# A change to a kernel

A Trainium2 kernel in Tile. Each change is traced through the code before it is run; then its result is given, and at the end why.

## The inputs

From the reference program:

~~~python
D_MODEL = 1024
BATCH = 1
SEQ = 512
DEPTH = 2
GRID_W = 64
CTX_LEN = 256
EPS = 1e-6
N_MOD = 6
HEAD_DIM = 64
N_Q_HEADS = D_MODEL // 128
N_KV_HEADS = N_Q_HEADS // 4
Q_GROUP = N_Q_HEADS // N_KV_HEADS
Q_W = N_Q_HEADS * HEAD_DIM
KV_W = N_KV_HEADS * HEAD_DIM
Q_BLOCK = 128
ROPE_THETA = 10000.0
ROPE_AXIS_DIM = HEAD_DIM // 2
ROPE_FREQS = ROPE_AXIS_DIM // 2
GMLP_CHUNK = 128
GMLP_GROUPS = 4
GMLP_WIDTH = D_MODEL // 2
GMLP_GROUP_W = GMLP_WIDTH // GMLP_GROUPS
GLA_HEADS = 4
GLA_QK_W = D_MODEL // 4
GLA_V_W = D_MODEL // 2
GLA_DK = GLA_QK_W // GLA_HEADS
GLA_DV = GLA_V_W // GLA_HEADS
GLA_RANK = 16
GLA_TAU = 16.0
GLA_CHUNK = 64
FFN_HIDDEN = 128 * ((8 * D_MODEL // 3 + 127) // 128)
CONV_WIDTH = 3
IN_SPLITS = (GMLP_WIDTH, GMLP_WIDTH, Q_W, KV_W, KV_W, GLA_QK_W, GLA_QK_W, GLA_V_W, GLA_RANK, GLA_RANK, GLA_V_W, D_MODEL, D_MODEL, D_MODEL)
IN_WIDTH = sum(IN_SPLITS)
kernel_name = "hybrid_gated_branch_diffusion_block"
~~~

The reference program's inputs, by name, type and shape:

~~~text
x: float32 [1, 512, 1024]
c: float32 [1, 1024]
ctx: float32 [1, 256, 1024]
c_ctx: float32 [1024]
w_ada: float32 [2, 1024, 6144]
b_ada: float32 [2, 6144]
norm1_g: float32 [2, 1024]
norm2_g: float32 [2, 1024]
w_in: float32 [2, 1024, 6432]
q_norm_g: float32 [2, 64]
k_norm_g: float32 [2, 64]
gmlp_norm_g: float32 [2, 512]
w_spatial: float32 [2, 4, 128, 128]
b_spatial: float32 [2, 4, 128]
w_alpha2: float32 [2, 2, 16, 256]
b_alpha: float32 [2, 2, 256]
gla_norm_g: float32 [2, 512]
w_br_a: float32 [2, 512, 1024]
w_br_b: float32 [2, 512, 1024]
w_br_c: float32 [2, 512, 1024]
w_out: float32 [2, 1024, 1024]
w_ffn_up: float32 [2, 1024, 5632]
conv_w: float32 [2, 3, 5632]
conv_b: float32 [2, 5632]
w_ffn_down: float32 [2, 2816, 1024]
final_norm_g: float32 [1024]
~~~

## The kernel

This version passes the check below.

~~~python
import math
from contextlib import ExitStack
import numpy as np
import concourse.bass as bass
import concourse.tile as tile
from concourse import mybir
from concourse._compat import with_exitstack
F32 = mybir.dt.float32
F32R = mybir.dt.float32r
I32 = mybir.dt.int32
AF = mybir.ActivationFunctionType
ALU = mybir.AluOpType
PSUM = bass.MemoryType.PSUM
P = 128
D = 1024
KT = 8
TX = 512
TC = 256
TA = TX + TC
EPS = 1e-6
HID = 2816
NH = HID // P
GELU_C = 0.7978845608028654
GELU_A = 0.044715
RS2 = 0.7071067811865476
SWAP = [(i + 16) % 32 for i in range(32)]
C_N1, C_N2, C_BADA, C_QG, C_QGP, C_KG, C_KGP, C_GMG, C_BAL, C_GLG, C_CW, C_CB = (
    0, 8, 16, 64, 65, 66, 67, 68, 72, 76, 80, 80 + 132)
C_LAYER = 80 + 132 + 44
C_FNG = 2 * C_LAYER
C_EPS = C_FNG + 8
C_EPS4 = C_EPS + 1
NCV = C_EPS + 2
FB_W = (416, 512, 256)
@with_exitstack
def hybrid_kernel(ctx: ExitStack, tc: tile.TileContext, A: dict, out: bass.AP):
    nc = tc.nc
    V, S, G, TE = nc.vector, nc.scalar, nc.gpsimd, nc.tensor
    cnt = [0]
    ph = ["init"]
    pace = [None, None]
    def opened(name, bufs=1, **kw):
        cm = tc.tile_pool(name=name, bufs=bufs, **kw)
        return cm, cm.__enter__()
    def close(cm):
        cm.__exit__(None, None, None)
    def T(pl, shape, tag, dt=F32, bufs=None):
        cnt[0] += 1
        return pl.tile(shape, dt, tag=tag, name=f"{ph[0]}__{tag}_{cnt[0]}", **({} if bufs is None else {"bufs": bufs}))
    cp = ctx.enter_context(tc.tile_pool(name="const", bufs=1))
    wp = ctx.enter_context(tc.tile_pool(name="w", bufs=1))
    tp = ctx.enter_context(tc.tile_pool(name="tmp", bufs=1))
    hp = ctx.enter_context(tc.tile_pool(name="h", bufs=1))
    def tmp(w=TA, dt=F32):
        return T(tp, [P, w], "t", dt, bufs=4)
    def ftmp(w=TA, dt=F32):
        return T(tp, [P, w], "f", dt, bufs=2)
    ident = T(cp, [P, P], "ident")
    G.dma_start(out=ident, in_=A["ident"])
    cv = T(cp, [P, NCV], "cv")
    G.dma_start(out=cv, in_=A["cvec"])
    ones = T(cp, [P, 3, P], "ones")
    G.dma_start(out=ones, in_=A["ones"])
    mods = [T(cp, [P, 48, 2], f"mods{l}") for l in range(2)]
    amod = T(cp, [P, 8, 2], "amod")
    def wload(src, n=D):
        raw = T(wp, [P, D], "wr", bufs=4)
        nc.sync.dma_start(out=raw[:, :n], in_=src)
        return raw
    def ada_load(pl, src, nb):
        w = T(pl, [P, D], "wa", bufs=nb)
        nc.sync.dma_start(out=w, in_=src)
        return w
    def ada_tile(pl, cond, l, j, nb=2):
        w = ada_load(pl, A["w_ada"][l, j], nb)
        for i in range(2):
            junk = T(pl, [P, D], "junk", dt=mybir.dt.bfloat16, bufs=1)
            V.scalar_tensor_tensor(junk, w, 1.0, cond[:, i, :], ALU.mult, ALU.mult, accum_out=mods[l][:, j, i:i + 1])
    def ada(pl, cond, l, chunks, nb=2):
        for ch in chunks:
            for kt in range(KT):
                old, ph[0] = ph[0], f"ada{l}"
                with tc.issue_after(pace[0].ins):
                    ada_tile(pl, cond, l, ch * 8 + kt, nb)
                    if kt == KT - 1:
                        ada_bias(l, ch)
                ph[0] = old
                yield
    def first_mod(psf, k):
        raw = ada_load(condp, A["w_ada0"][k], 6)
        ps = T(psf, [P, 512], "fb")
        for q in range(KT):
            TE.matmul(out=ps[0:2, 0:P], lhsT=condT[:, 0, q, :], rhs=raw[:, q * P:(q + 1) * P],
                      start=(q == 0), stop=(q == KT - 1))
        b = C_BADA
        m = mods[0]
        with ExitStack() if k == 0 else tc.issue_after(pace[0].ins):
            ada_tile(condp, cond, 0, 8 + k, 6)
        S.activation(m[:, 8 + k, :], m[:, 8 + k, :], AF.Identity, bias=cv[:, b + 8 + k:b + 9 + k])
        V.scalar_tensor_tensor(amod[:, k, :], m[:, 8 + k, :], 1.0, cv[:, C_N1 + k:C_N1 + k + 1].to_broadcast([P, 2]),
                               ALU.add, ALU.mult)
        shr = T(xin, [2, P], "shr", bufs=2)
        S.copy(out=shr, in_=ps[0:2, 0:P])
        yield
        TE.transpose(ps[:, 256:258], shr, ident[0:2, 0:2])
        S.activation(m[:, k, :], ps[:, 256:258], AF.Identity, bias=cv[:, b + k:b + k + 1])
        yield
    def ada_bias(l, ch):
        c0 = l * C_LAYER + C_BADA + ch * 8
        m = mods[l][:, ch * 8:ch * 8 + 8, :]
        V.tensor_tensor(out=m, in0=m, in1=cv[:, c0:c0 + 8].unsqueeze(2).to_broadcast([P, 8, 2]), op=ALU.add)
    def drain(gen, n=None):
        while n is None or n > 0:
            if next(gen, "end") == "end":
                return
            if n is not None:
                n -= 1
    def ranges(W):
        return [(0, 0, TX)] if W == TX else [(0, 0, TX), (1, TX, TA)]
    def colmm(ps, lhsT, rhs, W):
        for _, a, b in ranges(W):
            TE.matmul(out=ps[:, a:b], lhsT=lhsT, rhs=rhs[:, a:b], start=True, stop=True)
    def rstd_of(ps, n):
        y0 = tmp()
        S.activation(y0[:, :n], ps, AF.Abs_reciprocal_sqrt, bias=cv[:, C_EPS:C_EPS + 1])
        y2 = tmp()
        S.activation(y2[:, :n], y0[:, :n], AF.Square, scale=RS2)
        V.scalar_tensor_tensor(y2[:, :n], ps, EPS, y2[:, :n], ALU.add, ALU.mult)
        V.scalar_tensor_tensor(y0[:, :n], y2[:, :n], 1.5, y0[:, :n], ALU.subtract, ALU.mult, reverse0=True)
        return y0
    def acc_sq(ss, first, x):
        n = x.shape[-1]
        if first:
            S.activation(ss[:, :n], x, AF.Square)
        else:
            sq = tmp()
            S.activation(sq[:, :n], x, AF.Square)
            V.tensor_tensor(out=ss[:, :n], in0=ss[:, :n], in1=sq[:, :n], op=ALU.add)
    def norm_r(ss, n, psb, tag):
        ps = T(psb, [P, 512], tag)
        TE.matmul(out=ps[:, :n], lhsT=ones[:, 0, :], rhs=ss[:, :n], start=True, stop=True)
        return rstd_of(ps[:, :n], n)
    def htiles():
        return ([T(hp, [P, TA], "hh", F32R, bufs=8) for _ in range(KT)],
                [T(hp, [P, TA], "hl", F32R, bufs=8) for _ in range(KT)])
    def set_amod(l, gcol, scale_ch):
        c = l * C_LAYER + gcol
        V.scalar_tensor_tensor(amod, mods[l][:, scale_ch * 8:scale_ch * 8 + 8, :], 1.0,
                               cv[:, c:c + 8].unsqueeze(2).to_broadcast([P, 8, 2]), ALU.add, ALU.mult)
    def h_tile(l, x, k, rg, r, shift_ch, h):
        i, a, b = rg
        n = b - a
        t = tmp()
        sh = mods[l][:, shift_ch * 8 + k, i:i + 1]
        hi, lo = h[0][k][:, a:b], h[1][k][:, a:b]
        V.scalar_tensor_tensor(t[:, :n], x[:, a:b], amod[:, k, i:i + 1], r[:, :n], ALU.mult, ALU.mult)
        S.activation(hi, t[:, :n], AF.Identity, bias=sh)
        return V.scalar_tensor_tensor(lo, t[:, :n], sh, hi.bitcast(F32), ALU.add, ALU.subtract)
    def split(hi, lo, src):
        S.copy(out=hi, in_=src)
        return V.tensor_tensor(out=lo, in0=src, in1=hi.bitcast(F32), op=ALU.subtract)
    def wsplit(raw, n):
        wh = T(wp, [P, 512], "wh", F32R, bufs=4)
        wl = T(wp, [P, 512], "wl", F32R, bufs=4)
        pace[1] = split(wh[:, :n], wl[:, :n], raw)
        return wh, wl
    def wsplits(raw, K, keep=None):
        if keep is not None:
            hi, lo = [T(*keep[:3], F32R, bufs=keep[3])[:, :K * P] for _ in range(2)]
            cuts = [(a, min(a + 512, K * P)) for a in range(0, K * P, 512)]
            for a, b in cuts:
                split(hi[:, a:b], lo[:, a:b], raw[:, a:b])
            return [(hi[:, a:b], lo[:, a:b]) for a, b in cuts]
        return [wsplit(raw[:, k0 * P:min(k0 + 4, K) * P], min(4, K - k0) * P) for k0 in range(0, K, 4)]
    def mm3(ps, w, k, K, hi, lo, rg):
        c = (k % 4) * P
        a_h, a_l = w[k // 4][0][:, c:c + P], w[k // 4][1][:, c:c + P]
        f, e = (k == 0), (k == K - 1)
        for _, a, b in rg:
            TE.matmul(out=ps[:, a:b], lhsT=a_h, rhs=hi[k][:, a:b], start=f, stop=False)
            TE.matmul(out=ps[:, a:b], lhsT=a_h, rhs=lo[k][:, a:b], start=False, stop=False)
        for _, a, b in rg:
            TE.matmul(out=ps[:, a:b], lhsT=a_l, rhs=hi[k][:, a:b], start=False, stop=e)
    def mtile_g(psb, raw, K, hi, lo, rg):
        ps = T(psb, [P, 1024], "big")
        if isinstance(rg, int):
            rg = ranges(rg)
        w = wsplits(raw, K)
        for k in range(K):
            mm3(ps, w, k, K, hi, lo, rg)
            if k % 2 == 1 and k < K - 1:
                yield
        return ps
    def mtile(*a):
        g = mtile_g(*a)
        while True:
            try:
                next(g)
            except StopIteration as e:
                return e.value
    def gelu2(dst, ps, t):
        S.activation(t, ps, AF.Square)
        V.scalar_tensor_tensor(t, t, 1.0 / GELU_A, ps, ALU.add, ALU.mult)
        S.activation(t, t, AF.Tanh, scale=GELU_C * GELU_A)
        V.scalar_tensor_tensor(dst, t, 1.0, ps, ALU.add, ALU.mult)
    spill, xsp = A["spill"], A["xsp"]
    ph[0] = "start"
    cond_cm, condp = opened("cond0")
    x_cm, xin = opened("xin")
    condT = T(xin, [P, 2, KT, 2], "condT")
    nc.sync.dma_start(out=condT[:, 0], in_=A["condT"])
    xres = []
    for k in range(KT):
        t = T(xin, [P, TA], "xin", bufs=8)
        nc.sync.dma_start(out=t, in_=A["xc"][:, k, :])
        xres.append(t)
    S.activation(condT[:, 1], condT[:, 0], AF.Tanh, scale=0.5)
    warm = T(xin, [P, 2], "warm")
    S.activation(warm, condT[:, 1, 0, :], AF.Abs_reciprocal_sqrt)
    V.scalar_tensor_tensor(condT[:, 0], condT[:, 1], 1.0, condT[:, 0], ALU.add, ALU.mult)
    V.tensor_scalar(out=condT[:, 0], in0=condT[:, 0], scalar1=0.5, scalar2=None, op0=ALU.mult)
    h = htiles()
    psf_cm, psf = opened("psf0", bufs=8, space=PSUM)
    ss = T(xin, [P, TA], "ss")
    for k in range(KT):
        acc_sq(ss, k == 0, xres[k])
    cond = T(condp, [P, 2, D], "cond")
    onef = T(xin, [P, P], "onef")
    G.memset(onef, 1.0)
    for i in range(2):
        for q0 in (0, 4):
            pc = T(psf, [P, 512], "fb")
            for q in range(q0, q0 + 4):
                dg = T(xin, [P, P], "dg", bufs=8)
                V.tensor_scalar(out=dg, in0=ident, scalar1=condT[:, 0, q, i:i + 1], scalar2=None, op0=ALU.mult)
                TE.matmul(out=pc[:, (q - q0) * P:(q - q0 + 1) * P], lhsT=onef, rhs=dg, start=True, stop=True)
            S.copy(out=cond[:, i, q0 * P:(q0 + 4) * P], in_=pc)
    rr = []
    for l in range(2):
        W = TA if l == 0 else TX
        ntx = 6 if l == 0 else 4
        lc = l * C_LAYER
        hh, hl = h
        ph[0] = f"L{l}fb"
        def h_next(k, rg):
            return h_tile(l, xres[k], k, rg, rr[rg[0]], 0, h)
        vs_cm, vsp = opened("vst%d" % l, side="right")
        vst = [T(vsp, [P, 256], "vst", F32R, bufs=6) for _ in range(6)]
        qgs = T(vsp, [P, 2], "qgs")
        gv_cm, gvp = opened("gv%d" % l, side="right")
        gv = [T(gvp, [P, 512], "gv", bufs=6) for _ in range(6)]
        atok = [T(gvp, [P, 32], "atok", bufs=6) for _ in range(6)]
        al_cm, alp = opened("al%d" % l, side="right")
        wsp = T(alp, [P, 4, P], "wsp")
        bsp = T(alp, [P, 4, P], "bsp")
        v2 = [T(alp, [P, 512], "v2", bufs=6) for _ in range(ntx)]
        ssv = T(alp, [P, 24], "ssv")
        def v_part(tok):
            t = tmp()
            gelu2(v2[tok], v2[tok], t[:, :512])
            for g in range(4):
                j = ftmp()
                S.activation(j[:, :P], v2[tok][:, g * P:(g + 1) * P], AF.Square,
                             accum_out=ssv[:, tok * 4 + g:tok * 4 + g + 1])
        if l == 1:
            psf_cm, psf = opened("psf1", bufs=8, space=PSUM)
        order = (0, 1, 2) if l == 0 else (1, 0, 2)
        for gi in order:
            n = FB_W[gi]
            toks = range(ntx if gi == 1 else 6)
            begin = gi == order[0]
            if begin and l == 0:
                ada0 = ada(condp, cond, 0, (2,), 6)
                fm = [first_mod(psf, k) for k in range(KT)]
                rr = [norm_r(ss[:, a:b], b - a, psf, "fb") for i, a, b in ranges(TA)]
                next(fm[0])
                next(fm[0])
            if gi == 2:
                for tk in toks:
                    a, b = tk * P, (tk + 1) * P
                    ps = T(psf, [P, 512], "fb")[:, :n]
                    for k in range(KT):
                        wh, wl = [w_[:, (k % 2) * n:(k % 2 + 1) * n] for w_ in w[k // 2]]
                        TE.matmul(out=ps, lhsT=hh[k][:, a:b], rhs=wh, start=(k == 0), stop=False)
                        TE.matmul(out=ps, lhsT=hh[k][:, a:b], rhs=wl, start=False, stop=False)
                        TE.matmul(out=ps, lhsT=hl[k][:, a:b], rhs=wh, start=False, stop=(k == 7))
                    if tk % 2:
                        S.copy(out=gv[tk][:, 256:512], in_=ps)
                    else:
                        V.tensor_copy(out=gv[tk][:, 256:512], in_=ps)
                continue
            pss = [T(psf, [P, 512], "fb")[:, :n] for _ in toks]
            for k in range(KT):
                if k % 2 == 0:
                    raw = wload(A["w_fb%d" % gi][l, :, k * n:(k + 2) * n], 2 * n)
                wh, wl = wsplit(raw[:, (k % 2) * n:(k % 2 + 1) * n], n)
                if begin and l == 0:
                    for rg in ranges(W):
                        pace[0] = h_next(k, rg)
                    for k_ in ((1, 2, 1) if k == 0 else (k + 2, k + 1)):
                        if k_ < KT:
                            next(fm[k_])
                elif gi == 0 and l == 1:
                    h_next(k, (1, TX, TA))
                if begin and l == 1 and k == 4:
                    rr.append(norm_r(sss[1], TC, psf, "fb"))
                for tk in toks:
                    a, b = tk * P, (tk + 1) * P
                    TE.matmul(out=pss[tk], lhsT=hh[k][:, a:b], rhs=wh[:, :n], start=(k == 0), stop=False)
                    TE.matmul(out=pss[tk], lhsT=hh[k][:, a:b], rhs=wl[:, :n], start=False, stop=False)
                    TE.matmul(out=pss[tk], lhsT=hl[k][:, a:b], rhs=wh[:, :n], start=False, stop=(k == 7))
                pace[0] = pace[1]
                if l == 0 and gi == 1:
                    drain(ada0, 1)
                if l == 1 and k % 2 == 0:
                    drain(ada1, 1)
            if begin:
                with tc.issue_after(pace[1].ins):
                    V.tensor_scalar(out=qgs, in0=cv[:, lc + C_QG:lc + C_QG + 2], scalar1=0.125, scalar2=None,
                                    op0=ALU.mult)
                nc.sync.dma_start(out=wsp, in_=A["wsp"][l])
                nc.sync.dma_start(out=bsp, in_=A["bsp"][l])
                if l == 0:
                    nc.sync.dma_start(out=A["csp"], in_=cond[0:1])
            if gi == 0:
                close(x_cm)
            if order.index(gi) == 1:
                w = []
                for k in range(0, KT, 4):
                    w += wsplits(wload(A["w_fb2"][l, :, k * FB_W[2]:(k + 4) * FB_W[2]]), KT)
            for tk in toks:
                ps = pss[tk]
                if gi == 0:
                    S.copy(out=atok[tk], in_=ps[:, 128:160])
                    v4 = vst[tk].rearrange("p (a b) -> p a b", b=64)
                    src = ps[:, 0:128].rearrange("p (a b) -> p a b", b=64)
                    split(v4[:, 0:4:3, :], v4[:, 1:3, :], src)
                    V.tensor_copy(out=gv[tk][:, 0:256], in_=ps[:, 160:416])
                elif tk % 2:
                    S.copy(out=v2[tk], in_=ps)
                else:
                    V.tensor_copy(out=v2[tk], in_=ps)
        for tk in range(ntx):
            v_part(tk)
        close(psf_cm)
        if l == 0:
            close(cond_cm)
        psb_cm, psb = opened("psb%d" % l, bufs=3, space=PSUM)
        psm_cm, psm = opened("psm%d" % l, bufs=2, space=PSUM)
        yp_cm, yp = opened("y%d" % l)
        def ytile():
            return T(yp, [P, W], "y", F32R, bufs=12), T(yp, [P, W], "y", F32R, bufs=12)
        ph[0] = f"L{l}gla"
        yc_h, yc_l = [], []
        gla_cm, gp = opened("gla%d" % l)
        a1T = T(gp, [32, TA], "a1T")
        w2 = T(gp, [32, 4, P], "w2")
        G.dma_start(out=w2, in_=A["w2"][l])
        amask = T(gp, [P, 2, P], "amask", I32)
        G.dma_start(out=amask, in_=A["amask"])
        smask = T(gp, [P, TA], "smask", mybir.dt.bfloat16)
        G.memset(smask, 1.0)
        G.memset(smask[:, ::64], 0.0)
        at = T(psb, [P, 1024], "big")
        for tk in range(6):
            TE.transpose(at[0:32, tk * P:(tk + 1) * P], atok[tk], ident)
        S.copy(out=a1T, in_=at[0:32, :TA])
        def gla_decay(pair):
            ep, em, dcs = [], [], []
            for hd in (2 * pair, 2 * pair + 1):
                pz = T(psb, [P, 1024], "big")
                colmm(pz, w2[:, hd, :], a1T, TA)
                ba = cv[:, lc + C_BAL + hd:lc + C_BAL + hd + 1]
                e_ = T(gp, [P, TA], "E+", bufs=3)
                z_ = T(gp, [P, TA], "E-", bufs=3)
                S.activation(e_, pz[:, :TA], AF.Abs, bias=ba)
                V.tensor_scalar(out=z_, in0=pz[:, :TA], scalar1=ba, scalar2=0.0, op0=ALU.add, op1=ALU.min)
                S.activation(e_, e_, AF.Exp, scale=-1.0)
                ep.append(e_)
                em.append(z_)
            for z_, e_ in zip(em, ep):
                S.activation(e_, e_, AF.Ln, bias=1.0)
            for z_, e_ in zip(em, ep):
                V.tensor_tensor(out=z_, in0=z_, in1=e_, op=ALU.subtract)
                V.tensor_tensor_scan(z_[0:64], smask[0:64], z_[0:64], 0.0, ALU.mult, ALU.add)
                V.tensor_tensor_scan(z_[64:128, ::-1], smask[64:128], z_[64:128, ::-1], 0.0, ALU.mult, ALU.add)
                S.activation(e_, z_, AF.Exp, scale=1.0 / 16)
                S.activation(z_, z_, AF.Exp, scale=-1.0 / 16)
                dec = T(gp, [P, 12], "dec", bufs=4)
                e3 = e_.rearrange("p (c j) -> p c j", j=64)
                V.tensor_copy(out=dec[0:64], in_=e3[0:64, :, 63])
                V.tensor_copy(out=dec[64:128], in_=e3[64:128, :, 0])
                dcs.append(dec)
            return ep, em, dcs
        first = gla_decay(0)
        ph[0] = f"L{l}gmlp"
        rv = T(alp, [P, 24], "rv")
        rw = T(alp, [P, 24], "rw")
        n4 = ntx * 4
        V.tensor_scalar(out=ssv[:, :n4], in0=ssv[:, :n4], scalar1=1.0 / P, scalar2=4 * EPS, op0=ALU.mult, op1=ALU.add)
        S.activation(rv[:, :n4], ssv[:, :n4], AF.Abs_reciprocal_sqrt)
        S.activation(rw[:, :n4], rv[:, :n4], AF.Square, scale=RS2)
        V.tensor_tensor(out=rw[:, :n4], in0=rw[:, :n4], in1=ssv[:, :n4], op=ALU.mult)
        V.scalar_tensor_tensor(rv[:, :n4], rw[:, :n4], 1.5, rv[:, :n4], ALU.subtract, ALU.mult, reverse0=True)
        for tk in range(ntx):
            V.tensor_tensor(out=v2[tk].rearrange("p (g c) -> p g c", c=P), in0=v2[tk].rearrange("p (g c) -> p g c", c=P),
                            in1=rv[:, tk * 4:tk * 4 + 4].unsqueeze(2).to_broadcast([P, 4, P]), op=ALU.mult)
        ya_h, ya_l = [], []
        def gmlp_u(g):
            pu = mtile(psb, wload(A["w_u"][l, g]), KT, hh, hl, W)
            u2 = tmp()
            t = tmp()
            gelu2(u2[:, :W], pu[:, :W], t[:, :W])
            return u2
        def gmlp_f(g, u2):
            pf = T(psb, [P, 1024], "big")
            for tk in range(ntx):
                TE.matmul(out=pf[:, tk * P:(tk + 1) * P], lhsT=v2[tk][:, g * P:(g + 1) * P], rhs=wsp[:, g, :],
                          start=True, stop=True)
            f = ftmp()
            V.scalar_tensor_tensor(f[:, :W].rearrange("p (n i) -> p n i", i=P), pf[:, :W].rearrange("p (n i) -> p n i", i=P),
                                   cv[:, lc + C_GMG + g:lc + C_GMG + g + 1],
                                   bsp[:, g, :].unsqueeze(1).to_broadcast([P, ntx, P]), ALU.mult, ALU.add)
            V.scalar_tensor_tensor(f[:, :W], f[:, :W], 0.5, u2[:, :W], ALU.mult, ALU.mult)
            hi, lo = ytile()
            split(hi, lo, f[:, :W])
            ya_h.append(hi)
            ya_l.append(lo)
        prev = None
        for g in range(4):
            u2 = gmlp_u(g)
            if prev is not None:
                gmlp_f(g - 1, prev)
            prev = u2
        gmlp_f(3, prev)
        close(al_cm)
        def merge(name, step, gate, yh, yl, mo):
            for m in range(8):
                old, ph[0] = ph[0], f"L{l}{name}"
                pg = yield from mtile_g(psb, wload(A["w_g"][l, gate * 8 + m]), KT, hh, hl, W)
                ph[0] = f"L{l}{name}"
                th = ftmp()
                S.activation(th[:, :W], pg[:, :W], AF.Tanh, scale=0.5)
                ph[0] = old
                yield
                old, ph[0] = ph[0], f"L{l}{name}"
                if m % 2 == 0:
                    raw = wload(A["w_br"][l, gate * 4 + m // 2])
                if len(mo) > 3:
                    drain(*mo[3])
                py = mtile(psb, raw[:, (m % 2) * 512:(m % 2 + 1) * 512], 4, yh, yl, W)
                pace[0] = V.scalar_tensor_tensor(th[:, :W], th[:, :W], 1.0, py[:, :W], ALU.add, ALU.mult)
                if step > 0:
                    pv = T(mo[0], [P, W], "pv", bufs=1)
                    nc.sync.dma_start(out=pv[:, :W], in_=spill[m, :, :W])
                    V.tensor_tensor(out=th[:, :W], in0=th[:, :W], in1=pv[:, :W], op=ALU.add)
                if step < 2:
                    nc.sync.dma_start(out=spill[m, :, :W], in_=th[:, :W])
                else:
                    hi = T(mo[0], [P, W], "m", F32R, bufs=16)
                    lo = T(mo[0], [P, W], "m", F32R, bufs=16)
                    S.activation(hi, th[:, :W], AF.Identity, scale=0.5)
                    V.scalar_tensor_tensor(lo, th[:, :W], 0.5, hi.bitcast(F32), ALU.mult, ALU.subtract)
                    mo[1].append(hi)
                    mo[2].append(lo)
                ph[0] = old
                yield
        fill = merge("mga", 0, 0, ya_h, ya_l, () if l == 0 else (None, None, None, (ada1, 1)))
        ph[0] = f"L{l}gla"
        gb_cm, gb = opened("glb%d" % l, side="right")
        zb = []
        for i in range(2):
            z = T(gb, [P, 4, P], f"zb{i}")
            G.memset(z, 0.0)
            zb.append(z)
        def gla_pair(pair, dk):
            ep, em, dcs = dk
            pq = mtile(psb, wload(A["w_gq"][l, pair]), KT, hh, hl, W)
            qin, kin = ep, em
            for i in range(2):
                for d in range(2):
                    q_ = ep[i][d * 64:d * 64 + 64, :W]
                    V.scalar_tensor_tensor(q_, pq[i * 64:i * 64 + 64, :W], 0.125, q_, ALU.mult, ALU.mult)
            pk = mtile(psb, wload(A["w_gk"][l, pair]), KT, hh, hl, TA)
            kst = []
            for i in range(2):
                for d in range(2):
                    k_ = em[i][d * 64:d * 64 + 64]
                    V.tensor_tensor(out=k_, in0=pk[i * 64:i * 64 + 64, :TA], in1=k_, op=ALU.mult)
                ks = tmp()
                V.tensor_tensor(out=ks.rearrange("p (c j) -> p c j", j=64),
                                in0=kin[i].rearrange("p (c j) -> p c j", j=64),
                                in1=dcs[i].unsqueeze(2).to_broadcast([P, 12, 64]), op=ALU.mult)
                kst.append(ks)
            yield
            kt_, sl, am_ = [], [], [[], []]
            def attend(i):
                for t0, t1 in ((0, 4), (4, 6))[:len(ranges(W))]:
                    n_ = t1 - t0
                    for d in range(2):
                        pa = T(psm, [P, 512], "sm")
                        for tk in range(t0, t1):
                            a, b = tk * P, (tk + 1) * P
                            TE.matmul(out=pa[:, (tk - t0) * P:(tk - t0 + 1) * P],
                                      lhsT=kin[i][d * 64:d * 64 + 64, a:b], rhs=qin[i][d * 64:d * 64 + 64, a:b],
                                      start=True, stop=True)
                        V.copy_predicated(zb[d][:, :n_, :], amask[:, d, :].unsqueeze(1).to_broadcast([P, n_, P]),
                                          pa[:, :n_ * P].rearrange("p (t i) -> p t i", i=P))
                    am = T(gb, [P, n_, P], f"am{t0}", bufs=2)
                    V.tensor_tensor(out=am, in0=zb[0][:, :n_, :], in1=zb[1][:, :n_, :], op=ALU.add)
                    am_[i] += [am[:, j, :] for j in range(n_)]
            for i in range(2):
                pt = T(psb, [P, 1024], "big")
                for tk in range(6):
                    TE.transpose(pt[:, tk * P:(tk + 1) * P], kst[i][:, tk * P:(tk + 1) * P], ident)
                ktok = T(gb, [P, TA], "ktok", bufs=2)
                S.copy(out=ktok, in_=pt[:, :TA])
                kt_.append(ktok)
                sall = T(gb, [P, 12, P], "sall", bufs=2)
                G.memset(sall[0:64, 8, :], 0.0)
                G.memset(sall[64:128, 11, :], 0.0)
                sl.append(sall)
            attend(0)
            yield
            def useg(i, cs_):
                ho = (2 * pair + i) * P
                pu = []
                for par in range(2):
                    pb = T(psm, [P, 512], "sm")
                    for n_, c in enumerate(cs_[par::2]):
                        TE.matmul(out=pb[:, n_ * P:(n_ + 1) * P],
                                  lhsT=kt_[i][par * 64:par * 64 + 64, (c // 2) * P:(c // 2 + 1) * P],
                                  rhs=gv[c // 2][par * 64:par * 64 + 64, ho:ho + P], start=True, stop=True)
                    pu.append(pb)
                return pu
            def step(i, pu, c0, r0, c, cn):
                n_ = (c - c0) // 2
                V.scalar_tensor_tensor(sl[i][r0:r0 + 64, cn, :], sl[i][r0:r0 + 64, c, :], dcs[i][r0:r0 + 64, c:c + 1],
                                       pu[c % 2][r0:r0 + 64, n_ * P:(n_ + 1) * P], ALU.mult, ALU.add)
            def ctx_states(i):
                pu = useg(i, [8, 9, 10, 11])
                for c, cn, c_, cn_ in ((8, 9, 11, 10), (9, 10, 10, 9), (10, 11, 9, 8), (11, 0, 8, 7)):
                    step(i, pu, 8, 0, c, cn)
                    step(i, pu, 8, 64, c_, cn_)
            def x_states(i):
                pu = useg(i, list(range(8)))
                for j in range(7):
                    step(i, pu, 0, 0, j, j + 1)
                    step(i, pu, 0, 64, 7 - j, 6 - j)
            def outp(i):
                hd = 2 * pair + i
                ho = hd * P
                po = T(psb, [P, 1024], "big")
                for tk in range(ntx):
                    TE.matmul(out=po[:, tk * P:(tk + 1) * P], lhsT=gv[tk][:, ho:ho + P], rhs=am_[i][tk],
                              start=True, stop=False)
                    for cc in range(2):
                        c = 2 * tk + cc
                        TE.matmul(out=po[:, c * 64:c * 64 + 64], lhsT=sl[i][:, c, :],
                                  rhs=qin[i][:, c * 64:c * 64 + 64], start=False, stop=(cc == 1))
                sq = tmp()
                S.activation(sq[:, :W], po[:, :W], AF.Square)
                o_s = qin[i]
                V.tensor_scalar(out=o_s[:, :W], in0=po[:, :W], scalar1=cv[:, lc + C_GLG + hd:lc + C_GLG + hd + 1],
                                scalar2=None, op0=ALU.mult)
                return sq
            def onorm(i, sq):
                p2 = T(psb, [P, 1024], "big")
                colmm(p2, ones[:, 2, :], sq, W)
                r = rstd_of(p2[:, :W], W)
                V.tensor_tensor(out=qin[i][:, :W], in0=qin[i][:, :W], in1=r[:, :W], op=ALU.mult)
            def ogate(i):
                hd = 2 * pair + i
                pr = mtile(psb, wload(A["w_r"][l, hd]), KT, hh, hl, W)
                o_s, th = qin[i], kin[i]
                S.activation(th[:, :W], pr[:, :W], AF.Tanh, scale=0.5)
                V.scalar_tensor_tensor(th[:, :W], th[:, :W], 1.0, pr[:, :W], ALU.add, ALU.mult)
                V.scalar_tensor_tensor(o_s[:, :W], o_s[:, :W], 0.5, th[:, :W], ALU.mult, ALU.mult)
                hi, lo = ytile()
                split(hi, lo, o_s[:, :W])
                yc_h.append(hi)
                yc_l.append(lo)
            ctx_states(0)
            yield
            attend(1)
            x_states(0)
            yield
            ctx_states(1)
            yield
            sq0 = outp(0)
            x_states(1)
            yield
            sq1 = outp(1)
            onorm(0, sq0)
            yield
            onorm(1, sq1)
            ogate(0)
            ogate(1)
        for pair in range(2):
            dk = first if pair == 0 else gla_decay(1)
            if pair == 1:
                drain(fill, 3)
            for _ in gla_pair(pair, dk):
                drain(fill, 3)
        drain(fill)
        close(gla_cm)
        close(gb_cm)
        close(gv_cm)
        ph[0] = f"L{l}att"
        yb_h, yb_l = [], []
        att_cm, ap = opened("att%d" % l)
        pre_cm, pp = opened("attp%d" % l)
        cs = T(pp, [P, 2, TX], "cs")
        nc.sync.dma_start(out=cs, in_=A["cs"])
        def qk_rope(ps, W_, g, gp_):
            sq = tmp()
            S.activation(sq[:, :W_], ps[:, :W_], AF.Square)
            sh = tmp()
            V.stream_shuffle(sh[:, :TX], ps[:, :TX], SWAP)
            qn = T(pp, [P, TA], "qn", bufs=2)
            V.scalar_tensor_tensor(qn[:, :TX], ps[:, :TX], g, cs[:, 0, :], ALU.mult, ALU.mult)
            if W_ > TX:
                V.tensor_scalar(out=qn[:, TX:W_], in0=ps[:, TX:W_], scalar1=g, scalar2=None, op0=ALU.mult)
            V.scalar_tensor_tensor(sh[:, :TX], sh[:, :TX], gp_, cs[:, 1, :], ALU.mult, ALU.mult)
            V.tensor_tensor(out=qn[:, :TX], in0=qn[:, :TX], in1=sh[:, :TX], op=ALU.add)
            return qn, sq
        def qk_norm(qn, sq, W_):
            p2 = T(psb, [P, 1024], "big")
            colmm(p2, ones[:, 1, :], sq, W_)
            r = rstd_of(p2[:, :W_], W_)
            V.tensor_tensor(out=qn[:, :W_], in0=qn[:, :W_], in1=r[:, :W_], op=ALU.mult)
        khh = [T(ap, [P, TA], f"khh{i}", F32R) for i in range(2)]
        kl = T(ap, [P, TA], "kl", F32R)
        qst = {}
        def kstack(kn):
            for i in range(2):
                kk, r = khh[i], slice(i * 64, i * 64 + 64)
                for d in range(2):
                    S.copy(out=kk[d * 64:d * 64 + 64], in_=kn[r])
                V.tensor_tensor(out=kl[r], in0=kn[r], in1=kk[r].bitcast(F32), op=ALU.subtract)
        def qstack(t, qn):
            for i in range(2):
                qs = T(ap, [P, W], "qs", F32R, bufs=8)
                r0, r1 = i * 64, 64 - i * 64
                S.copy(out=qs[r0:r0 + 64], in_=qn[r0:r0 + 64, :W])
                V.tensor_tensor(out=qs[r1:r1 + 64], in0=qn[r0:r0 + 64, :W], in1=qs[r0:r0 + 64].bitcast(F32),
                                op=ALU.subtract)
                qst[t, i] = qs
        fill = merge("mgc", 1, 2, yc_h, yc_l, (ap,))
        pend = None
        for t in range(-1, 4):
            if t < 0:
                ps = mtile(psb, wload(A["w_k"][l]), KT, hh, hl, TA)
                now = qk_rope(ps, TA, cv[:, lc + C_KG:lc + C_KG + 1], cv[:, lc + C_KGP:lc + C_KGP + 1])
            else:
                ps = mtile(psb, wload(A["w_q"][l, t]), KT, hh, hl, W)
                now = qk_rope(ps, W, qgs[:, 0:1], qgs[:, 1:2])
            if pend is not None:
                qk_norm(pend[0], pend[1], TA if t == 0 else W)
                if t == 0:
                    kstack(pend[0])
                else:
                    qstack(t - 1, pend[0])
            pend = now
        drain(fill, 4)
        qk_norm(pend[0], pend[1], W)
        qstack(3, pend[0])
        close(pre_cm)
        drain(fill, 4)
        run_cm, rp = opened("attr%d" % l)
        units = [(t, i, qt) for t in range(4) for i in range(2) for qt in range(ntx)]
        ys, prs, pts = {}, {}, {}
        def keys(qt):
            return [(0, TX), (TX, TA)] if qt < 4 else [(TX, TA)]
        def scores(u):
            t, i, qt = u
            r0, q0 = i * 64, qt * P
            kr = keys(qt)
            c0 = kr[0][0]
            qs = qst[t, i]
            ps = T(psb, [P, 1024], "big")
            for a, b in kr:
                TE.matmul(out=ps[:, a:b], lhsT=qs[:, q0:q0 + P], rhs=khh[i][:, a:b], start=True, stop=False)
                TE.matmul(out=ps[:, a:b], lhsT=qs[r0:r0 + 64, q0:q0 + P], rhs=kl[r0:r0 + 64, a:b], start=False, stop=True)
            st = T(rp, [P, 4], "st", bufs=4)
            V.reduce_max(out=st[:, 0:1], in_=ps[:, c0:TA], axis=mybir.AxisListType.X, negate=True)
            pr = T(rp, [P, TA], "pr", bufs=2)
            S.activation(pr[:, c0:TA], ps[:, c0:TA], AF.Exp, bias=st[:, 0:1], accum_out=st[:, 1:2])
            V.reciprocal(out=st[:, 2:3], in_=st[:, 1:2])
            V.tensor_scalar(out=pr[:, c0:TA], in0=pr[:, c0:TA], scalar1=st[:, 2:3], scalar2=None, op0=ALU.mult)
            prs[u] = pr
        def turn(u):
            t, i, qt = u
            k0, qq = keys(qt)[0][0] // P, qt % 2
            if qq == 0:
                pts[t, i, qt // 2] = (T(rp, [P, 6, 256], "pt", F32R, bufs=4), T(rp, [P, 6, 256], "pt", F32R, bufs=4))
            pth, ptl = pts[t, i, qt // 2]
            pr = prs.pop(u)
            for ka in range(k0, 6, 3) if k0 == 0 else (k0,):
                kb = min(ka + 3, 6)
                pt = T(psm, [P, 512], "sm")
                for kt in range(ka, kb):
                    TE.transpose(pt[:, (kt - ka) * P:(kt - ka + 1) * P], pr[:, kt * P:(kt + 1) * P], ident)
                src = pt[:, :(kb - ka) * P].rearrange("p (k q) -> p k q", q=P)
                split(pth[:, ka:kb, qq * P:(qq + 1) * P], ptl[:, ka:kb, qq * P:(qq + 1) * P], src)
        def weigh(u):
            t, i, qt = u
            qh = qt // 2
            k0 = keys(qt)[0][0] // P
            r0, r1 = i * 64, 64 - i * 64
            pth, ptl = pts.pop((t, i, qh))
            pv = T(psm, [P, 512], "sm")
            for kt in range(k0, 6):
                vv = vst[kt][:, i * P:(i + 1) * P]
                TE.matmul(out=pv[:, :256], lhsT=vv, rhs=pth[:, kt, :], start=(kt == k0), stop=False)
                TE.matmul(out=pv[:, :256], lhsT=vv, rhs=ptl[:, kt, :], start=False, stop=(kt == 5))
            if t not in ys:
                ys[t] = T(rp, [P, W], "yraw", bufs=1)
            y = ys[t]
            yo = T(rp, [P, 256], "yo", bufs=1)
            S.copy(out=yo[r0:r0 + 64], in_=pv[r1:r1 + 64, :256])
            V.tensor_tensor(out=y[r0:r0 + 64, qh * 256:qh * 256 + 256], in0=pv[r0:r0 + 64, :256],
                            in1=yo[r0:r0 + 64], op=ALU.add)
            if i == 1 and qt == ntx - 1:
                hi, lo = ytile()
                split(hi, lo, y)
                yb_h.append(hi)
                yb_l.append(lo)
        nu = len(units)
        due = 2.0
        mo = []
        fill_b = merge("mgb", 2, 1, yb_h, yb_l, mo)
        for s in range(nu + 4):
            if s < nu:
                scores(units[s])
            if 0 <= s - 2 < nu:
                turn(units[s - 2])
            if s < nu:
                due += 34 / nu
                while due >= 1.0:
                    if next(fill, "end") == "end":
                        drain(fill_b, 1)
                    due -= 1.0
            if 0 <= s - 4 < nu and units[s - 4][2] % 2 == 1:
                weigh(units[s - 4])
        drain(fill)
        close(run_cm)
        close(att_cm)
        close(vs_cm)
        if l == 0:
            cond_cm, condp = opened("cond1", side="right")
            cond = T(condp, [P, 2, D], "cond")
            nc.sync.dma_start(out=cond, in_=A["csp"][0].partition_broadcast(P))
            ada0 = ada(condp, cond, 0, (4, 3, 5))
            ada1 = ada(condp, cond, 1, (1, 0, 2, 4, 3, 5))
        ph[0] = f"L{l}mgb"
        mp_cm, mp = opened("m%d" % l, side="right")
        mh, ml = [], []
        mo += [mp, mh, ml, (ada0, 2) if l == 0 else (ada1, 1)]
        drain(fill_b)
        close(yp_cm)
        ph[0] = f"L{l}wo"
        x_cm, xpool = opened("x%d" % l)
        xm = [T(xpool, [P, W], "x", bufs=8) for _ in range(KT)]
        rgs = ranges(TA) if l == 0 else [(0, 0, 256), (0, 256, 512)]
        set_amod(l, C_N2, 4)
        h = htiles()
        def resid(m, ps, rg, gate_ch, x0):
            i, a, b = rg
            pace[0] = V.scalar_tensor_tensor(xm[m][:, a:b], ps[:, a:b], mods[l][:, gate_ch * 8 + m, i:i + 1], x0, ALU.mult, ALU.add)
        rr = []
        def two_parts(src, K, ah, al, done, ll, shift_ch, keep, nkeep, late):
            sss = [T(xpool, [P, TX], "ss", bufs=2) for _ in rgs]
            kept = {}
            extra = list(range(2, 2 + nkeep))
            second = [7, 6] + [m for m in range(6) if m not in extra] + extra
            for n_, rg in enumerate(rgs):
                for x_, m in enumerate(range(KT) if n_ == 0 else second):
                    if m in kept:
                        w, ps = kept.pop(m)
                    else:
                        w, ps = wsplits(wload(src(m), K * P), K, keep if n_ == 0 and m in extra else None), None
                    k0 = 0
                    if ps is not None:
                        k0 = K - 1
                    else:
                        ps = T(psb, [P, 1024], "big")
                    if late and n_ == 0 and m == 0:
                        w1, ps1 = wsplits(wload(src(1), K * P), K), T(psb, [P, 1024], "big")
                        for w_, p_ in ((w, ps), (w1, ps1)):
                            for k in range(K - 1):
                                mm3(p_, w_, k, K, ah, al, [rg])
                        kept[1] = w1, ps1
                        k0 = K - 1
                    for k in range(k0, K):
                        mm3(ps, w, k, K, ah, al, [rg])
                    if n_ == 0 and (m >= 6 or m in extra):
                        kept[m] = w, None
                    done(n_, rg, m, ps)
                    acc_sq(sss[n_], x_ == 0, xm[m][:, rg[1]:rg[2]])
                    if n_ == 1 and x_ == 1:
                        rr[:] = [norm_r(sss[0], rgs[0][2] - rgs[0][1], psm, "sm")]
                    if n_ == 1 and x_ >= 4:
                        for k in (2 * x_ - 8, 2 * x_ - 7):
                            if ll is None:
                                final(rgs[0], rr[0], k)
                            else:
                                h_tile(ll, xm[k], k, rgs[0], rr[0], shift_ch, h)
            return sss[1]
        def wo_done(n_, rg, m, ps):
            _, a, b = rg
            x0 = ftmp()
            nc.sync.dma_start(out=x0[:, a:b], in_=A["xc"][:, m, a:b] if l == 0 else xsp[m, :, a:b])
            resid(m, ps, rg, 2, x0[:, a:b])
        nk = 2 if l == 0 else 4
        kp_cm, kpl = opened("wk%d" % l)
        ss1 = two_parts(lambda m: A["w_o"][l, m], KT, mh, ml, wo_done, l, 3, (kpl, [P, D], "wk", 2 * nk), nk, False)
        close(kp_cm)
        close(mp_cm)
        ph[0] = f"L{l}ffn"
        ff_cm, fp = opened("ffn%d" % l, side="right")
        acts = {}
        def up_half(j, half, pu=None):
            jj = half * NH + j
            if pu is None:
                pu = mtile(psb, wload(A["w_up"][l, jj]), KT, h[0], h[1], W)
            ac = T(fp, [P, W], "ac", bufs=4)
            cwt = [cv[:, lc + C_CW + tap * 44 + jj:lc + C_CW + tap * 44 + jj + 1] for tap in range(3)]
            S.activation(ac, pu[:, :W], AF.Identity, bias=cv[:, lc + C_CB + jj:lc + C_CB + jj + 1], scale=cwt[1])
            for _, a, b in ranges(W):
                V.scalar_tensor_tensor(ac[:, a + 1:b], pu[:, a:b - 1], cwt[0], ac[:, a + 1:b], ALU.mult, ALU.add)
                pace[0] = V.scalar_tensor_tensor(ac[:, a:b - 1], pu[:, a + 1:b], cwt[2], ac[:, a:b - 1], ALU.mult, ALU.add)
            return ac
        def up(j):
            pus = [None, None]
            if j == 0:
                pus = [T(psb, [P, 1024], "big") for _ in range(2)]
                ws = [wsplits(wload(A["w_up"][l, half * NH]), KT) for half in range(2)]
                for n_, rg in enumerate(rgs):
                    for k in range(KT):
                        for i in range(2):
                            mm3(pus[i], ws[i], k, KT, h[0], h[1], [rg])
                        if n_ == 0 and k == 3:
                            rr.append(norm_r(ss1, rgs[1][2] - rgs[1][1], psm, "sm"))
                            for k_ in range(KT):
                                h_tile(l, xm[k_], k_, rgs[1], rr[1], 3, h)
            g_ = up_half(j, 0, pus[0])
            v_ = up_half(j, 1, pus[1])
            th = ftmp()
            S.activation(th[:, :W], g_, AF.Tanh, scale=0.5)
            V.scalar_tensor_tensor(th[:, :W], th[:, :W], 1.0, g_, ALU.add, ALU.mult)
            V.scalar_tensor_tensor(th[:, :W], th[:, :W], 0.5, v_, ALU.mult, ALU.mult)
            hi = T(fp, [P, W], "act", F32R, bufs=18)
            lo = T(fp, [P, W], "act", F32R, bufs=18)
            split(hi, lo, th[:, :W])
            acts[j] = (hi, lo)
            drain(ada0 if l == 0 else ada1, 1)
        groups = [(0, 8), (8, 16), (16, 22)]
        for gi, (g0, g1) in enumerate(groups):
            for j in range(g0, g1):
                if j not in acts:
                    up(j)
            if g1 < NH:
                up(g1)
            ah = [acts[j][0] for j in range(g0, g1)]
            al = [acts[j][1] for j in range(g0, g1)]
            last = g1 == NH
            if last and l == 0:
                h = htiles()
                set_amod(1, C_N1, 1)
            def final(rg, r, k):
                _, a, b = rg
                x_ = xm[k][:, a:b]
                V.scalar_tensor_tensor(x_, x_, cv[:, C_FNG + k:C_FNG + k + 1], r[:, :b - a], ALU.mult, ALU.mult)
                nc.sync.dma_start(out=out[:, k, a:b], in_=x_)
            def down_done(n_, rg, m, ps):
                resid(m, ps, rg, 5, xm[m][:, rg[1]:rg[2]])
                if l == 0 and n_ == 0:
                    nc.sync.dma_start(out=xsp[m], in_=xm[m][:, :TX])
            if last:
                ss1 = two_parts(lambda m: A["w_dn"][l, m, :, g0 * P:g1 * P], g1 - g0, ah, al, down_done,
                                1 if l == 0 else None, 0,
                                (fp, [P, TA], "act", 18) if l == 0 else (fp, [P, TA], "wk", 8), 3 if l == 0 else 4, True)
                continue
            for m in range(KT):
                raw = wload(A["w_dn"][l, m, :, g0 * P:g1 * P], (g1 - g0) * P)
                ps = mtile(psb, raw, g1 - g0, ah, al, W)
                for rg in ranges(W):
                    resid(m, ps, rg, 5, xm[m][:, rg[1]:rg[2]])
                if l == 0:
                    drain(ada1, 1)
        if l == 0:
            sss = [None, ss1]
            xres = xm
        else:
            rr.append(norm_r(ss1, 256, psm, "sm"))
            for k in range(KT):
                final(rgs[1], rr[1], k)
        close(ff_cm)
        if l == 1:
            close(cond_cm)
            close(x_cm)
        close(psm_cm)
        close(psb_cm)
def _mt(w):
    L, K, M = w.shape
    return np.ascontiguousarray(
        w.reshape(L, K // P, P, M // P, P).transpose(0, 3, 2, 1, 4).reshape(L, M // P, P, K))
def _pc(v):
    return v.reshape(-1, P).T
def _layout(I):
    I = {k: np.asarray(v) for k, v in I.items()}
    L = 2
    f32 = np.float32
    A = {}
    xc = np.concatenate([I["x"][0], I["ctx"][0]], axis=0)
    A["xc"] = np.ascontiguousarray(xc.T.reshape(KT, P, TA).transpose(1, 0, 2))
    wa = I["w_ada"]
    A["w_ada0"] = _mt(wa[:1, :, :D])[0]
    cT = np.stack([I["c"].reshape(D), I["c_ctx"].reshape(D)], axis=1)
    A["condT"] = np.ascontiguousarray(cT.reshape(KT, P, 2).transpose(1, 0, 2))
    A["w_ada"] = np.ascontiguousarray(wa.transpose(0, 2, 1).reshape(L, 48, P, D))
    w = I["w_in"]
    o = np.cumsum([0, 512, 512, 512, 128, 128, 256, 256, 512, 16, 16, 512, 1024, 1024, 1024])
    u, v, q, k, vv, gq, gk, gv, af, ab, r, ga, gb, gc = [w[:, :, o[i]:o[i + 1]] for i in range(14)]
    groups = [np.concatenate([vv, af, ab, gv[:, :, :256]], axis=2), v, gv[:, :, 256:]]
    for i, g in enumerate(groups):
        n = g.shape[2]
        A["w_fb%d" % i] = np.ascontiguousarray(g.reshape(L, KT, P, n).transpose(0, 2, 1, 3).reshape(L, P, KT * n))
    A["w_u"], A["w_k"], A["w_gq"], A["w_gk"], A["w_r"] = _mt(u), _mt(k)[:, 0], _mt(gq), _mt(gk), _mt(r)
    A["w_k"] = np.ascontiguousarray(A["w_k"])
    perm = np.concatenate([np.concatenate([np.arange(t * 64, t * 64 + 64), np.arange((t + 4) * 64, (t + 4) * 64 + 64)])
                           for t in range(4)])
    A["w_q"] = _mt(q[:, :, perm])
    A["w_g"] = np.concatenate([_mt(ga), _mt(gb), _mt(gc)], axis=1)
    br = []
    for name in ("w_br_a", "w_br_b", "w_br_c"):
        b = I[name]
        if name == "w_br_b":
            b = b[:, perm, :]
        t = _mt(b)
        br.append(t.reshape(L, 4, 2, P, 512).transpose(0, 1, 3, 2, 4).reshape(L, 4, P, 1024))
    A["w_br"] = np.ascontiguousarray(np.concatenate(br, axis=1))
    A["w_o"], A["w_up"], A["w_dn"] = _mt(I["w_out"]), _mt(I["w_ffn_up"]), _mt(I["w_ffn_down"])
    A["wsp"] = np.ascontiguousarray(I["w_spatial"].transpose(0, 3, 1, 2))
    A["bsp"] = np.ascontiguousarray(np.broadcast_to(I["b_spatial"][:, None], (L, P, 4, P)))
    w2 = np.zeros((L, 32, 4, P), f32)
    a2 = I["w_alpha2"].reshape(L, 2, 16, 4, 64)
    w2[:, 0:16, :, 0:64] = a2[:, 0]
    w2[:, 16:32, :, 64:128] = a2[:, 1]
    A["w2"] = w2
    cols = []
    sw = np.arange(64).reshape(2, 2, 16)[:, ::-1].reshape(64)
    for l in range(L):
        cols += [_pc(I["norm1_g"][l]), _pc(I["norm2_g"][l]), _pc(I["b_ada"][l])]
        for n in ("q_norm_g", "k_norm_g"):
            g = I[n][l]
            cols += [np.tile(g, 2)[:, None], np.tile(g[sw], 2)[:, None]]
        cols.append(_pc(I["gmlp_norm_g"][l]))
        ba = I["b_alpha"][l].reshape(2, 4, 64)
        cols.append(np.concatenate([ba[0].T, ba[1].T], axis=0))
        cols.append(_pc(I["gla_norm_g"][l]))
        for t in range(3):
            cols.append(_pc(I["conv_w"][l, t]))
        cols.append(_pc(I["conv_b"][l]))
    cols.append(_pc(I["final_norm_g"]))
    cols += [np.full((P, 1), EPS, f32), np.full((P, 1), 4 * EPS, f32)]
    A["cvec"] = np.ascontiguousarray(np.concatenate(cols, axis=1).astype(f32, copy=False))
    A["ident"] = np.eye(P, dtype=f32)
    bd = np.zeros((P, P), f32)
    bd[:64, :64] = 1.0 / 64
    bd[64:, 64:] = 1.0 / 64
    A["ones"] = np.ascontiguousarray(np.stack([np.full((P, P), 1.0 / D, f32), bd, np.full((P, P), 1.0 / P, f32)], axis=1))
    t = np.arange(TX)
    inv = (f32(10000.0) ** (-np.arange(16, dtype=f32) / f32(16))).astype(f32)
    d = np.arange(64)
    pos = np.where((d < 32)[:, None], (t // 64)[None], (t % 64)[None]).astype(f32)
    ang = (pos * inv[d % 16][:, None]).astype(f32)
    sgn = np.where(d % 32 < 16, f32(-1), f32(1))[:, None]
    A["cs"] = np.ascontiguousarray(np.stack([np.tile(np.cos(ang), (2, 1)), np.tile(np.sin(ang) * sgn, (2, 1))],
                                            axis=1).astype(f32))
    j = np.arange(P)[:, None]
    i = np.arange(P)[None]
    same = (j // 64) == (i // 64)
    A["amask"] = np.ascontiguousarray(np.stack([same & (j <= i), same & (j >= i)], axis=1).astype(np.int32))
    return A
def kernel(**inputs):
    import concourse.bacc as _bacc
    from concourse.bass_utils import run_bass_kernel_spmd as _run
    arrays = _layout(inputs)
    nc = _bacc.Bacc("TRN2", target_bir_lowering=False, num_devices=1, dynamic_dma_scratch_size=4096)
    A = {}
    for n, a in arrays.items():
        A[n] = nc.dram_tensor(n, a.shape, mybir.dt.from_np(a.dtype), kind="ExternalInput").ap()
    A["spill"] = nc.dram_tensor("spill", (KT, P, TA), F32, kind="Internal").ap()
    A["csp"] = nc.dram_tensor("csp", (1, 2, D), F32, kind="Internal").ap()
    A["xsp"] = nc.dram_tensor("xsp", (KT, P, TX), F32, kind="Internal").ap()
    o = nc.dram_tensor("outT", (P, KT, TX), F32, kind="ExternalOutput").ap()
    with tile.TileContext(nc) as tc:
        with tc.manual_schedule(engines={mybir.EngineType.PE}):
            hybrid_kernel(tc, A, o)
    r = _run(nc, [arrays], core_ids=[0])
    y = r.results[0]["outT"]
    return np.ascontiguousarray(y.transpose(2, 1, 0).reshape(1, TX, D))
~~~

## The check

Each version is built for the chip and then run in the instruction-level simulator with its race detector on. The run must end, and the outputs must be finite and agree with the reference within bounds. A version can fail by a data race, a semaphore race, a deadlock, NaN or inf, wrong values, a read of memory that it has not written, or a refusal by the build. The simulator fills memory that was never written with NaN and refuses most reads of bytes that still belong to an earlier tile. Tile gives a tile its slot at its first write; tiles of one tag take their slots in the order in which the code first writes them, while other ready work may be reordered; a deadlock over slots is found when the kernel is built.

## Change 1, to the kernel above

~~~diff
--- before.py
+++ after.py
@@ -188,7 +188,7 @@
         w = wsplits(raw, K)
         for k in range(K):
             mm3(ps, w, k, K, hi, lo, rg)
-            if k % 2 == 1 and k < K - 1:
+            if k < K - 1:
                 yield
         return ps
     def mtile(*a):
@@ -448,7 +448,7 @@
                     raw = wload(A["w_br"][l, gate * 4 + m // 2])
                 if len(mo) > 3:
                     drain(*mo[3])
-                py = mtile(psb, raw[:, (m % 2) * 512:(m % 2 + 1) * 512], 4, yh, yl, W)
+                py = yield from mtile_g(psb, raw[:, (m % 2) * 512:(m % 2 + 1) * 512], 4, yh, yl, W)
                 pace[0] = V.scalar_tensor_tensor(th[:, :W], th[:, :W], 1.0, py[:, :W], ALU.add, ALU.mult)
                 if step > 0:
                     pv = T(mo[0], [P, W], "pv", bufs=1)
@@ -599,9 +599,9 @@
         for pair in range(2):
             dk = first if pair == 0 else gla_decay(1)
             if pair == 1:
-                drain(fill, 3)
+                drain(fill, 7)
             for _ in gla_pair(pair, dk):
-                drain(fill, 3)
+                drain(fill, 7)
         drain(fill)
         close(gla_cm)
         close(gb_cm)
@@ -662,11 +662,11 @@
                 else:
                     qstack(t - 1, pend[0])
             pend = now
-        drain(fill, 4)
+        drain(fill, 9)
         qk_norm(pend[0], pend[1], W)
         qstack(3, pend[0])
         close(pre_cm)
-        drain(fill, 4)
+        drain(fill, 9)
         run_cm, rp = opened("attr%d" % l)
         units = [(t, i, qt) for t in range(4) for i in range(2) for qt in range(ntx)]
         ys, prs, pts = {}, {}, {}
@@ -697,6 +697,8 @@
             pth, ptl = pts[t, i, qt // 2]
             pr = prs.pop(u)
             for ka in range(k0, 6, 3) if k0 == 0 else (k0,):
+                if ka == 3:
+                    more()
                 kb = min(ka + 3, 6)
                 pt = T(psm, [P, 512], "sm")
                 for kt in range(ka, kb):
@@ -727,22 +729,26 @@
                 yb_h.append(hi)
                 yb_l.append(lo)
         nu = len(units)
-        due = 2.0
+        due = [4.0]
         mo = []
         fill_b = merge("mgb", 2, 1, yb_h, yb_l, mo)
+        def more():
+            if due[0] >= 1.0:
+                if next(fill, "end") == "end":
+                    drain(fill_b, 1)
+                due[0] -= 1.0
         for s in range(nu + 4):
             if s < nu:
                 scores(units[s])
+                due[0] += 80.0 / nu
             if 0 <= s - 2 < nu:
                 turn(units[s - 2])
-            if s < nu:
-                due += 34 / nu
-                while due >= 1.0:
-                    if next(fill, "end") == "end":
-                        drain(fill_b, 1)
-                    due -= 1.0
+            more()
             if 0 <= s - 4 < nu and units[s - 4][2] % 2 == 1:
                 weigh(units[s - 4])
+                more()
+            while due[0] >= 2.0:
+                more()
         drain(fill)
         close(run_cm)
         close(att_cm)
~~~

### Trace

**Step 1. Hunks.**
- `mtile_g` now yields after every k but the last (K=8: 7 yields, before 3; K=4: 3). It touches the suspended "big" tile of `psb` (3 slots, 2 banks each) and "wh"/"wl" (4 each).
- `merge` runs `py` through `yield from`, so `py` and `th` ("f", 2 slots) live across yields.
- The GLA drains go from 3 to 7.
- Both attention drains go from 4 to 9.
- `turn` calls `more()` before its second transpose group (`ka == 3`).
- The unit loop paces with `due = [4.0]` and 80/nu per unit, stepping through `more()`.

**Step 2. Yields per merge.** For each m: 7 (pg), 1 (after `th`), 3 (py), 1 (end), so 12. Eight m give 96; before it was 3+1+1 = 5 per m, 40 in all.

**Step 3. GLA phase.** `gla_pair` yields 7 times. The drains are 7·7 for pair 0, 7 at pair 1, and 7·7 again: 105 against 96. Tag "y" has 12 slots. `ya` holds 8, and pair 0's two `ogate` calls take 4, which fills it. Pair 1's `ogate` needs `ya` slots, so the mga merge must have issued its last `py` matmuls first. All 105 steps precede those `ogate` calls, and step 96 is the last yield. That order holds.

**Step 4. PSUM slots.** Can a merge hold two "big" tiles? `S.activation(th[:, :W], pg[:, :W], AF.Tanh, scale=0.5)` is the last reader of `pg` and precedes the `py` allocation, so the suspended part carries one tile. The foreground then has two slots. `gla_decay(1)` uses two `pz` tiles in turn, each read by S and V work that needs no later PE instruction. `outp`, `onorm` and `qk_norm` take one at a time with readers of the same kind; `scores` takes one too, but its Exp also needs a "pr" slot (2 slots), which the later transposes of `turn(units[s - 2])` free.

The open accumulation group shares no bank with foreground matmuls, because each "big" tile owns two whole banks. The `first_mm` clear described in the Trainium skill's PSUM page stays inside the bank written. In `mm3`, 0:512 and 512:768 are separate banks, each with its own start at k=0.

**Step 5. Weight slots.** A suspended pg holds two "wh" and two "wl"; a suspended py holds one of each. A foreground K=8 `mtile` needs two of each, 4 at most. `raw` in "wr" (4 slots) is read by `wsplits` before the first yield; only the branch weight survives from even to odd m, as one slot.

**Step 6. `th` across yields.** Who else writes tag "f"? `v_part` and `gmlp_f` come before mga starts, and `wo_done` and `up` after `drain(fill_b)`. Neither `gla_pair` nor the attention code calls `ftmp`. Within one merge the next `th` comes after the last one's use, and there are two slots.

**Step 7. "pv" in pool `ap`.** `T(mo[0], ...)` runs in the 12th step. The first drain ends at step 9 (after py k=0), `close(pre_cm)` follows, and the second drain covers 10..18, so "pv" is created after `pre` closes and before `attr` opens. Formerly step 5 fell in that same window.

**Step 8. Does `fill_b` run too far?** With `mo` empty, `mo[0]` would fail once `py` completes, and `yh[k]` needs `yb_h`. After 18 steps, 78 yields of `fill` remain. The budget is 4+80 = 84, so steps 79..84 go to `fill_b`: six. Its first eight steps cover pg and the yield after `th`; six stop after k=5 of pg. Rounding in 80/48 can only lose one. `mo` is filled before `drain(fill_b)`. Its open "big" tile meets only scores and weigh work.

**Step 9. Slots of "y" in attention.** `yc` has 8 tiles, and `yb` for t=0 and t=1 takes 4: full. The split for t=2 therefore waits for `yc_h[0]` and `yc_l[0]`, last read by k=0 of py at m=7. That is merge step 84+7+1+1 = 93, or step 75 of the unit loop. Meanwhile t=3's first `y` write waits for "yraw" (1 slot), which holds its `pv` in `psm` (2 slots). Two such held tiles would stop the next transpose, and PE runs in program order, so this could deadlock.

**Step 10. Layer 0, nu=48, rate 5/3.** At s=0, due is 5.67: four steps, 1.67 left. s=1 makes 6 in total, s=2 8, s=3 10, s=4 12, s=5 14, s=6 15, s=7 17, s=8 19 with 0 left. After that the pattern repeats every six trips with +10: s=12 gives 25, so s=42 gives 25+50 = 75.

t=2 ends with unit 35, weighed at s=39. Unit 37 is weighed at s=41, holding one `psm` slot. At s=42 `turn` of unit 40 (qt=4) needs one tile at a time and has the other slot; then `more()` issues step 75. Unit 39 is weighed only at s=43. If rounding delays step 75, the `more()` after `turn` at s=43 issues it, still before that `weigh`, and `turn(41)` (qt=5) also needs one tile. No cycle forms. The old pacing reached its release at s=42 too.

**Step 11. Layer 1, nu=32, rate 2.5.** t=2 ends with unit 23 at s=27. At s=28 the budget is 4+72.5 = 76.5 and less than 2 is left over, so at least 75 steps are done, before unit 25 is weighed at s=29. t=3's final pair needs step 76, long before s=35.

**Step 12. `more` inside `turn`.** The name is bound before the loop calls `turn`, and `fill` is read at call time. The call falls between two transpose groups with separate `psm` tiles; `pth` and `ptl` are already named and their ranges stay disjoint. At s=48..51 nothing more is added to `due[0]`, and `drain(fill)` finds `fill` already at its end.

**Step 13. Ada pacing.** `drain(*mo[3])` still runs once per m, before py. `pace[0]` is still the latest earlier V instruction, so the order edges point backwards. `ph[0]` alters names only, and `cnt` keeps them unique. No operand or shape is new.

**Step 14. Weighing.** The riskiest place is the `yc` release against t=3's `weigh` in layer 0, closed by the `more()` after `turn(units[s - 2])` at s=42 or 43. The remaining doubt is slot behaviour in the scheduler. The forecast is a pass.

Verdict before the run: it passes the check (chance of passing: 87 in 100).

### Result

The version passed the check.

## Why change 1 passed

A near version read memory that it had not written, or went out of bounds:

~~~text
RuntimeError: Attempt to read data for sbuf tensor init__mods0_4_75 (id: 9) accessed memory that's uninitialized
~~~

From that version to this one:

~~~diff
--- before.py
+++ after.py
@@ -741,5 +741,5 @@
             if s < nu:
                 scores(units[s])
-                due[0] += 84.0 / nu
+                due[0] += 80.0 / nu
             if 0 <= s - 2 < nu:
                 turn(units[s - 2])
~~~

The weakest place is how far `fill_b` runs while `mo` is still empty. After two `drain(fill, 9)` calls, 96 - 18 = 78 yields of `fill` remain. `due = [4.0]` plus `80.0 / nu` per unit gives at most 84 calls, so at most six reach `fill_b`. One m of `merge` takes seven yields in pg and one after `th`. The ninth call evaluates `if len(mo) > 3: drain(*mo[3])`, so six calls stop short of it.

With `84.0 / nu` the total is 88 and `fill_b` gets ten. The ninth finds `mo` empty, skips the drain for m=0 and goes on into py. Layer 0 later sets `(ada0, 2)`. Eight drains of two give 16 tiles, exactly chunks 4 and 3, which `set_amod(l, C_N2, 4)` and the `h_tile` calls with `shift_ch` 3 consume. With 14, the last two tiles of chunk 3 and its `ada_bias` are not issued before those reads. The near run reports an uninitialized read of `init__mods0_4_75`. The likely reader is `h_tile` through `sh` for k=6 or 7; the message names no instruction.

The deciding rule comes from the code: a tile read in program order needs its write issued earlier. The line that keeps it right is `due[0] += 80.0 / nu`.

On a chip. No chip run of this version is shown, and a pass in the simulator leaves that open.

The trace in hindsight. The forecast was right. Step 8 decided it: its count of six `fill_b` calls against eight safe ones is correct. It missed why eight is the limit. It feared `mo[0]` at the end of py, the twelfth call, while the skipped ada drain already bites at the ninth.

False steps:
- Step 13, "still runs once per m": layer 0's mga (`()`) and both mgc merges (`(ap,)`) never run it, and in mgb it depends on `mo` being filled. Nor is `pace[0]` the latest earlier V instruction: it is the last one recorded there, and the V work of `wsplit`, for one, follows it. The order edges still point backwards.
- Step 8, "meets only scores and weigh work": in layer 0 the 79th call comes at s=44, and `turn` runs until s=49.

The pass settles the doubt about a slot deadlock at the `yc` release for this build. No step rested on left-out lines.

To carry over. When a change re-paces a generator that tests a list filled later, count its calls up to the first such test, here `len(mo) > 3`, and check whether the side work it triggers, here `ada0`, has any slack before its results are read.
